# A change to a kernel

A Trainium2 kernel in raw Bass. Each change is traced through the code before it is run; then its result is given, and at the end why.

## The inputs

From the reference program:

~~~python
D_MODEL = 1024
BATCH = 1
SEQ = 256
DEPTH = 4
CHUNK = 64
N_MIXERS = 3
HEAD_DIM = 64
N_HEADS = D_MODEL // HEAD_DIM
D_FF = -(-8 * D_MODEL // (3 * 256)) * 256
RMS_EPS = 1e-6
ROPE_THETA = 10000.0
RW_DECAY_LORA = max(32, int(round(1.8 * D_MODEL ** 0.5 / 32)) * 32)
RW_AAA_LORA = max(32, int(round(1.8 * D_MODEL ** 0.5 / 32)) * 32)
RW_MV_LORA = max(32, int(round(1.3 * D_MODEL ** 0.5 / 32)) * 32)
RW_GATE_LORA = max(32, int(round(0.6 * D_MODEL ** 0.8 / 32)) * 32)
RW_GN_EPS = HEAD_DIM * 1e-5
SB_QBLOCK = 128
DS_TOPK_MAX = 256
DS_IDX_HEADS = 8
DS_IDX_DIM = 64
DS_QBLOCK = CHUNK
DS_IN_WIDTH = 3 * D_MODEL + DS_IDX_HEADS * DS_IDX_DIM + DS_IDX_DIM + DS_IDX_HEADS
N_RWKV = (DEPTH + 2) // 3
N_SB = (DEPTH + 1) // 3
N_DSA = DEPTH // 3
DEPTH_2 = 2
H_NA = 4
H_DIL = 6
H_GQ = 6
H_GKV = 2
NA_W = H_NA * HEAD_DIM
DIL_W = H_DIL * HEAD_DIM
GQ_W = H_GQ * HEAD_DIM
GKV_W = H_GKV * HEAD_DIM
D_MIX = NA_W + DIL_W + GQ_W
GRID_W = 64
NA_KH_MAX = 8
NA_KW = 16
def setup_inputs(seed=0):
    out = dict(first_inputs(seed))
    for name, value in second_inputs(seed + 1).items():
        if name != "x":
            out[name + "_2"] = value
    return out
def setup_inputs(seed=0):
    import zlib
    import numpy as np
    out = dict(_drawn_inputs(seed))
    spreads = {}
    factors = {'norm_ffn': 2.986,
     'rw_w1': 8.0,
     'rw_w2': 8.0,
     'rw_v0': 45.346,
     'rw_v1': 17.867,
     'rw_k_k': 4.075,
     'rw_ln_w': 5.504,
     'ds_q_norm': 8.0,
     'ds_k_norm': 8.0,
     'q_norm_g_2': 4.538,
     'k_norm_g_2': 4.429,
     'out_norm_g_2': 2.856,
     'norm2_g_2': 3.694,
     'conv_b_2': 5.477,
     'rw_v2': 6.867,
     'rpb_2': 3.196}
    for name, (base, spread) in spreads.items():
        noise = np.random.default_rng([zlib.crc32(name.encode()), seed]).standard_normal(out[name].shape)
        drawn = base * np.exp(spread * noise) if base else spread * noise
        out[name] = jnp.asarray(drawn.astype(out[name].dtype))
    for name, factor in factors.items():
        out[name] = (out[name] * factor).astype(out[name].dtype)
    return out
~~~

## The kernel

This version passes the check below. Parts that the changes do not touch are left out, as marked.

~~~python
import numpy as np
import concourse.bass as bass
from concourse import mybir
from contextlib import ExitStack, contextmanager
D, S, P = 1024, 256, 128
KT = D // P
NT = S // P
NH, HD = 16, 64
F_FF = 2816
FT = F_FF // P
CH = 64
N_SEL, IDX_HEADS = 64, 8
# ... lines 13 to 18 left out
FULL = [("rwkv", 0), ("ffn", 0), ("stick", 0), ("ffn", 1), ("dsa", 0), ("ffn", 2), ("rwkv", 1), ("ffn", 3),
        ("multi", 0), ("ffn", 4), ("multi", 1), ("ffn", 5)]
PROJ = {"rwkv": 24, "stick": 24, "dsa": 30, "multi": 24}
# ... lines 22 to 28 stand in the diff
               ("level0t", CH)] \
        + [(f"level{i}", CH) for i in range(6)]:
    TAB[_n] = (_at, _w)
    _at += _w
TAB_W = _at
FIRST_W = TAB["ident"][0]
VEC = {}
_at = 0
for _n, _w in ([(f"mix_g{i}", KT) for i in range(6)] + [(f"ffn_g{i}", KT) for i in range(6)]
# ... lines 38 to 42 left out
    VEC[_n] = (_at, _w)
    _at += _w
# ... lines 45 to 48 left out
class Steps:
    def __init__(self, eng, sem):
        self.eng, self.sem, self.n, self.off = eng, sem, 0, 0
    def did(self, ins):
        ins.then_inc(self.sem, 1)
        self.n += 1
    def settle(self):
        self.eng.wait_ge(self.sem, self.off + self.n)
    @contextmanager
    def repeat(self, count, per, first=0):
# ... lines 59 to 106 left out
def build_program(nc, layers, x_in, wa, wd, tab_in, vec_in, na_in, out):
# ... lines 108 to 113 left out
    with ctx:
        def sb(name, shape):
            return ctx.enter_context(nc.sbuf_tensor(name, shape, f32))
# ... lines 117 to 119 left out
        qkv = sb("qkv", [P, 32, S])
        vtok = sb("vtok", [P, NT, D])
        oT = sb("oT", [P, KT, S])
# ... lines 123 to 148 left out
        def T(name):
            a, w = TAB[name]
            return tab[:, a:a + w]
# ... lines 152 to 155 left out
        banks = ctx.enter_context(nc.psum_tensor("banks", [P, 8, 512], f32))
        B = [banks[:, i, :] for i in range(8)]
        sems = {}
        for n in ("const_loaded tab_loaded x_loaded x_added sq_ready ssum_ready std_ready h_ready a_used d_used "
# ... lines 160 to 163 left out
                  "nr_in nr_mm nr_std qk_ready idx_mm idx_relu idx_added na_loaded "
                  "on_sq on_sum on_std on_ready "
                  "xx_ready xm_ready lora1_mm lora1_hi lora1_ready lora2_mm lora2_ready kk_sq kk_sum kk_std kk_inv kk_spread kk_done "
# ... lines 167 to 173 stand in the diff
            sems[n] = ctx.enter_context(nc.semaphore(n))
        a_loaded = [ctx.enter_context(nc.semaphore(f"a_loaded{i}")) for i in range(4)]
        d_loaded = [ctx.enter_context(nc.semaphore(f"d_loaded{i}")) for i in range(2)]
        s = sems
        block = ctx.enter_context(nc.Block())
# ... lines 179 to 184 left out
        CHN = S // CH
# ... lines 186 to 196 left out
        scb, sck = [[by_parity(t) for t in level_part(what, 4096 // 2)] for what in range(2)]
# ... lines 198 to 201 left out
        def X_of(q, h, n, e):
            a = P * n + CH * e
            return X_[q][h, a:a + CH]
        def X_half(a, e):
            return X_[a // 2].rearrange("p (n e d) -> p e n d", n=KT, e=2)[:, e, :, :]
        def XT_of(q, h, n, t):
            a = P * n + CH * t
            return XT_[q][h, a:a + CH]
        def Q_of(q, h, n, t):
            a = 512 * t + CH * n
            return Q_[q][h, a:a + CH]
        bb_tok = hT[:, :, :].rearrange("p a b -> p (a b)")
        v_tok = planes[:, 7, :]
        kb_tok = ring_d[:, :, :].rearrange("p a b -> p (a b)")
        def token(t, c, h, n):
            a = KT * P * (c // 2) + P * n + h.start
            return t[half_of(c), a:a + HD]
        def half_of(c):
            return slice(HD * (c % 2), HD * (c % 2) + HD)
        cum = ring_d[:, :, :].rearrange("p a b -> p (a b)").rearrange("p (n t) -> p n t", n=KT)
        extra = dec[:, :, :].rearrange("p a b -> p (a b)")[:, 0:KT * S].rearrange("p (n t) -> p n t", n=KT)
        gate = vtok[:, :, :].rearrange("p a b -> p (a b)").rearrange("p (n t) -> p n t", n=KT)
# ... lines 224 to 230 stand in the diff
        def eight(t):
            return t.rearrange("p (n d) -> p n d", n=KT)
        def level_bank(i):
            return eight(B[i])
# ... lines 235 to 241 left out
        def chain_bank(c, what):
            return B[{"r": 6, "s": 6, "y": 7}[what]] if c < 2 else B[{"r": 6, "s": 0, "y": 7}[what]] if c == 2 \
                else B[1]
        def y_part(i):
# ... lines 246 to 257 stand in the diff
                pe.wait_ge(s["w_lo"], L["us"] + n + 1)
                return w_split[:, (u + n) % 4, :, :]
# ... lines 260 to 276 left out
            def gather(n):
                q = 32 * (n % 4)
                return mm(B[2][q:q + 32, n // 4 * S:(n // 4 + 1) * S], T("head_sum"), extra[:, n, :],
# ... lines 280 to 352 left out
            def each_head(count=KT):
                for n in range(count):
                    for e in range(2):
                        yield n, slice(HD * e, HD * e + HD)
            def other(h):
                return slice(HD, P) if h.start == 0 else slice(0, HD)
# ... lines 359 to 365 stand in the diff
                if i >= 8:
# ... lines 367 to 374 stand in the diff
            if L["idx"]:
                pe.wait_ge(s["v_final"], 1)
# ... lines 377 to 384 left out
            def score_part(a, i):
# ... lines 386 to 390 left out
                for m in range(4 * (i % 2), 4 * (i % 2) + 4):
                    for e in range(2):
                        h = slice(HD * e, HD * e + HD)
                        for c in (a, a + 1):
                            left = qkv[h, 8 + m, tok(c)] if i >= 2 else oT[h, m, tok(c)]
                            last = mm(b[half_of(c), e, m % 4, :], left, qkv[h, m:m + 25:24, tok(c)],
# ... lines 397 to 438 left out
            def level_update(a, lv):
# ... lines 440 to 443 left out
                for n, e, t, h, half in blocks():
                    last = mm(level_bank(e)[half, n, :], XT_of(a // 2, h, n, t), Q_of(a // 2, h, n, t),
                              start=True, stop=True)
                last.then_inc(s["xn_mm"], 1)
            def last_turned(a, g):
# ... lines 449 to 452 left out
                for n, e, t, h, half in blocks(4 * g, 4):
                    last = mm(b[h, n % 4, t, :], Q_of(a // 2, h, n, t), XT_of(a // 2, h, n, t), start=True, stop=True)
                last.then_inc(s[f"xt_mm{g}"], 1)
            def right(c, first=True, second=True):
                b, half = eight(chain_bank(c, "r")[:, :]), half_of(c)
                if first:
                    if c == 0:
                        pe.wait_ge(s["score_ready"], 10 * r + 9)
                    if c in (1, 2):
                        pe.wait_ge(s["st_ready"], 3 * r + c)
                    for n, h in each_head():
                        last = mm(b[h, n, :], sck[c // 2][half, h.start // HD, n, CH:2 * CH], token(v_tok, c, h, n),
                                  start=(n == 0), stop=(c == 0), skip_group_check=True)
# ... lines 466 to 472 stand in the diff
                                  start=False, stop=True, skip_group_check=True)
                if second:
                    last.then_inc(s["rhs_mm"], 1)
            def solve(c):
# ... lines 477 to 482 left out
                for n, h in each_head():
                    last = mm(b[half_of(c), h.start // HD, n, :], XT_of(c // 2, h, n, c % 2), rhs_[h, n, :],
                              start=True, stop=True)
                last.then_inc(s["u_mm"], 1)
# ... lines 487 to 508 stand in the diff
                              start=False, stop=True, skip_group_check=True)
# ... lines 510 to 539 stand in the diff
                w, x = w_split[:, (u + 30 + k) % 4, :, :], rw_o_split
                for m in range(KT):
                    o, ms = B[RW_OUT_BANKS[m // 2]][:, (m % 2) * S:(m % 2 + 1) * S], slice(m * P, (m + 1) * P)
                    mm(o, w[:, 0, ms], x[:, 0, k, :], start=(k == 0 and m % 2 == 0), stop=False, skip_group_check=True)
                    mm(o, w[:, 0, ms], x[:, 1, k, :], start=False, stop=False, skip_group_check=True)
                    last = mm(o, w[:, 1, ms], x[:, 0, k, :], start=False, stop=(k == KT - 1), skip_group_check=True)
# ... lines 546 to 548 left out
            def bonus_sum(i):
# ... lines 550 to 554 left out
                mm(B[6 + i % 2][:, :], T("head_ones"), sq[:, 2 * i:2 * i + 2, :].rearrange("p a b -> p (a b)"),
# ... lines 556 to 590 left out
            right(0)
# ... lines 592 to 595 left out
            outputs_known(0)
            turned_zero(2, 0)
            turned_zero(2, 1)
            state(0)
            level_update(2, 1)
            outputs(0)
            level_product(2, 2)
            right(1, second=False)
# ... lines 604 to 610 stand in the diff
            level_product(2, 3)
            level_turned(2, 2, 0)
            level_turned(2, 2, 1)
            outputs_known(1)
            level_update(2, 3)
            state(1)
            level_product(2, 4)
            level_turned(2, 3, 0)
            level_turned(2, 3, 1)
# ... lines 620 to 645 stand in the diff
                out_unit(k)
        def rwkv_act(act, L, A, hi, root_table, inverse_root, step):
            u, r, j = L["u"], L["rw"], L["idx"]
            def split(n):
                hi(L, n)
            def xm_hi(group, p):
# ... lines 652 to 658 left out
                A(x_split[group % 3][:, 0, 2 * p:2 * p + 2, :], work[:, 2 * (p % 2):2 * (p % 2) + 2, :], ACT.Copy)\
                    .then_inc(s["xm_hi"], 1)
            def evac(n, k, row):
                act.wait_ge(s["a_used"], u + n + 1)
                return A(qkv[:, row, :], B[4 + k % 4][:, 0:S], ACT.Copy).then_inc(s["proj_evac"], 1)
            for p in range(4):
                xm_hi(0, p)
            for n in range(8):
# ... lines 667 to 669 left out
                A(extra[:, n, :], B[4 + n % 4][:, 0:S], ACT.Square, scale=V(f"k_k_{j}", n)).then_inc(s["kk_sq"], 1)
# ... lines 671 to 682 left out
            A(work_r[:, 7, :], work[:, 4, :], ACT.Copy).then_inc(s["lora1_hi"], 1)
            split(11)
            split(12)
            def rates(n):
# ... lines 687 to 692 left out
                A(qkv[:, n, :], B[b + 1][:, cols], ACT.Sigmoid, bias=V(f"a0_{j}", n)).then_inc(s["lora2_ready"], 1)
# ... lines 694 to 731 left out
            A(work_r[0:rows, 7, :], work[0:rows, 6, :], ACT.Copy).then_inc(s["gate_hi"], 1)
# ... lines 733 to 736 left out
            def evac_r(n):
                k = 16 + n
                act.wait_ge(s["a_used"], u + (22 + n if n else 20) + 1)
                A(hT[:, n, :], B[4 + k % 4][:, 0:S], ACT.Copy).then_inc(s["proj_evac"], 1)
            evac_r(0)
            split(24)
            def gates(n):
# ... lines 744 to 754 left out
                A(gate[:, n, :], B[p][:, 0:S], ACT.Copy).then_inc(s["gate_ready"], 1)
# ... lines 756 to 772 left out
            def tokens(i):
# ... lines 774 to 777 left out
                A((v_tok, kb_tok, bb_tok)[k][:, a:a + 512], B[i % 4][:, :], ACT.Copy).then_inc(s["tok_ready"], 1)
            def copy_x(a, lv):
                act.wait_ge(s["xn_mm"], 4 * (2 * r + a // 2) + lv)
                for e in range(2):
                    A(X_half(a, e), level_bank(e), ACT.Copy).then_inc(s["xn_ready"], 1)
            def copy_turned(a, lv, g):
                q = 2 * r + a // 2
                act.wait_ge(s[f"xt_mm{g}"], 6 * q + lv + 1)
                A(stream(XT_[a // 2], g), turned_bank(g), ACT.Copy).then_inc(s[f"xtn_ready{g}"], 1)
            def copy_rhs(c):
                act.wait_ge(s["rhs_mm"], 4 * r + c + 1)
                A(rhs_, eight(chain_bank(c, "r")[:, :]), ACT.Copy).then_inc(s["rhs_ready"], 1)
            def copy_u(c):
# ... lines 791 to 810 stand in the diff
            def gain(n):
                A(extra[:, n, :], gate[:, n, :], ACT.Copy, scale=V(f"ln_w_{j}", n)).then_inc(s["gain_ready"], 1)
# ... lines 813 to 819 left out
            if j == 0:
                for h in range(2):
                    A(v_first[:, 4 * h:4 * h + 4, :].rearrange("p a b -> p (a b)"),
                      qkv[:, 16 + 4 * h:20 + 4 * h, :].rearrange("p a b -> p (a b)"), ACT.Copy)
# ... lines 824 to 830 left out
            copies_turned(0, 5)
            copy_rhs(0)
# ... lines 833 to 872 stand in the diff
                last.then_inc(s["o_hi"], 4)
            for n in range(2, KT):
                split(30 + n)
        def rwkv_dve(dve, L, v, step, lo, add_banks):
            r, j, u = L["rw"], L["idx"], L["u"]
            def scaled(h):
                step.settle()
# ... lines 880 to 882 left out
            def shifted(h):
                dve.wait_ge(s["h_raw"], 2 * r + h + 1)
                t, d = hT[:, 4 * h:4 * h + 4, :], sq[:, 4 * h:4 * h + 4, :]
                v.tensor_tensor(d[:, :, 1:S], t[:, :, 0:S - 1], t[:, :, 1:S], ALU.subtract)
# ... lines 887 to 1003 left out
            for h in range(2):
# ... lines 1005 to 1007 left out
                ins = v.tensor_tensor(half_rows(oT, h), rows(0, h), rows(24, h), ALU.mult)
# ... lines 1009 to 1072 left out
            def unit_lower(a, e):
                dve.wait_ge(s["score_ready"], 10 * r + (8 if a else 2))
                lt = scb[a // 2][:, e, :, CH:2 * CH]
                v.tensor_tensor(lt, lt, wide("eye", KT), ALU.add).then_inc(s["lt_ready"], 1)
# ... lines 1077 to 1080 left out
            def factor(a, lv):
                dve.wait_ge(s["lx_mm"], 5 * (2 * r + a // 2) + lv)
                for t in range(2):
                    v.tensor_tensor(eight(stream(Q_[a // 2], t)), level_bank(t), wide(f"level{lv}", KT), ALU.mult)                        .then_inc(s["q_ready"], 1)
            def u_other(c):
                dve.wait_ge(s["u_mm"], 4 * r + c + 1)
                v.tensor_scalar(u_[c // 2][half_of(c), 1, :, :], u_banks()[half_of(c), 1, :, :], -1.0, None, ALU.mult)\
                    .then_inc(s["u_side"], 1)
            def carry(c):
                dve.wait_ge(s["st_mm"], 3 * r + c + 1)
                v.tensor_tensor(state_, eight(chain_bank(c, "s")[:, :]),
                                factors[:, :, c:c + 1].broadcast_to([P, KT, CH]), ALU.mult).then_inc(s["st_ready"], 1)
            def bonus(i):
                dve.wait_ge(s["rk_sum"], 4 * r + i + 1)
                q2 = sq[:, 2 * i:2 * i + 2, :].rearrange("p a b -> p (a b)")
                v.tensor_tensor(q2, B[6 + i % 2][:, :], qkv[:, 16 + 2 * i:18 + 2 * i, :].rearrange("p a b -> p (a b)"),
                                ALU.mult).then_inc(s["bonus_ready"], 1)
            def gated(n):
# ... lines 1099 to 1118 stand in the diff
                dve.wait_ge(s["rw_hi"], 3 * r + c + 1)
                v.tensor_tensor(rw_o_split[:, 1, :, tok(c)], oT[:, :, tok(c)],
                                rw_o_split[:, 0, :, tok(c)].bitcast(f32), ALU.subtract)
            for i in (5, 7, 9, 11):
                tokens(i)
            keys, queries = slice(CH, 2 * CH), slice(0, CH)
# ... lines 1125 to 1149 left out
            u_other(0)
            factor(2, 1)
# ... lines 1152 to 1190 stand in the diff
                v.tensor_tensor(rw_o_split[:, 1, o, tok(3)], oT[:, o, tok(3)],
                                rw_o_split[:, 0, o, tok(3)].bitcast(f32), ALU.subtract).then_inc(s["o_ready"], 4)
            for n in range(2, KT):
                low(30 + n)
            add_banks(L, RW_OUT_BANKS)
# ... lines 1196 to 1200 left out
        def squared(i):
            return extra[:, i % 4, :]
        def gained_(i):
            return extra[:, 4 + i % 4, :]
# ... lines 1205 to 1244 left out
        def att_pe(pe, L, unit, norm):
# ... lines 1246 to 1331 left out
                        last = nc.tensor.transpose(B[3][:, b * P:(b + 1) * P], p_[:, b * P:(b + 1) * P], T("ident"))
# ... lines 1333 to 1337 left out
            def pv(t):
                pe.wait_ge(s["pt_ready"], H + 2 * t + 2)
                pv_free(t)
                for st in range(NT):
                    for e in range(2):
                        h = slice(HD * e, HD * e + HD)
                        a = P if kind == "dsa" and st else 0
                        last = mm(pv_bank(L, t)[h, a:S], v_pair(t)[:, st * P + HD * e:st * P + HD * e + HD],
                                  turned(e)[:, st * S:(st + 1) * S - a], start=(st == 0), stop=(st == NT - 1),
                                  skip_group_check=True)
# ... lines 1348 to 1400 left out
            def suffix(h):
# ... lines 1402 to 1407 left out
                mm(b[:, S:384], T("tri"), soft_(h)[:, S:384], start=True, stop=True,
                   skip_group_check=True).then_inc(s["suffix_done"], 1)
            def stick_pv(t):
# ... lines 1411 to 1413 left out
                for e in range(2):
                    h = slice(HD * e, HD * e + HD)
                    mm(o[h, :], v_pair(t)[:, HD * e:HD * e + HD], logit_(2 * t + e)[:, 0:S], start=True, stop=False,
                       skip_group_check=True)
# ... lines 1418 to 1473 left out
        def att_act(act, L, A, hi, root, step, inverse_root):
# ... lines 1475 to 1477 left out
            def norm_rope_in(i):
# ... lines 1479 to 1483 left out
                A(gained_(i), qkv[:, row, :], ACT.Copy, scale=V(gain, row)).then_inc(s["nr_in"], 1)
# ... lines 1485 to 1487 left out
            def copy_v(t):
                act.wait_ge(s["vtok_done"], L["vt"] + t + 1)
                A(v_pair(t), turn_bank(kind, t), ACT.Copy).then_inc(s["vtok_ready"], 1)
# ... lines 1491 to 1499 left out
            def copy_turned(t, e):
# ... lines 1501 to 1504 left out
                A(turned(e)[:, 0:w], B[3][:, 0:w], ACT.Copy).then_inc(s["pt_ready"], 1)
            def out_pair(t):
                act.wait_ge(s["pv_done"], 2 * L["pairs"] + 2 * t + 2)
                if kind == "multi":
                    A(sq[:, t, :], pv_bank(L, t), ACT.Square).then_inc(s["on_sq"], 1)
                    A(qkv[:, t, :], pv_bank(L, t), ACT.Copy).then_inc(s["ot_evac"], 1)
                else:
                    A(x_split[2][:, 0, t, :], pv_bank(L, t), ACT.Copy).then_inc(s["o_hi"], 1)
# ... lines 1513 to 1518 left out
            def segment_high(seg):
                for n in range(*SEGMENTS[seg]):
                    act.wait_ge(s["on_ready"], 8 * L["multis"] + n + 1)
                    A(x_split[2][:, 0, n, :], qkv[:, n, :], ACT.Copy).then_inc(s["o_hi"], 1)
# ... lines 1523 to 1606 left out
        def att_dve(dve, L, v, step, lo, rms_inverse, add_banks):
# ... lines 1608 to 1611 left out
            def evac(n):
# ... lines 1613 to 1615 left out
                v.tensor_tensor(qkv[:, row, :], unit_bank(n)[:, 0:S], inv_rms(), ALU.mult).then_inc(s["proj_evac"], 1)
# ... lines 1617 to 1628 left out
            def norm_rope(i):
                rope, row, t1 = rope_of(kind, i // 2), 8 * (i % 2) + i // 2, work[:, 6, :]
                x, dst = gained_(i), qkv[:, row, :]
                dve.wait_ge(s["nr_std"], H + i + 1)
                if rope:
# ... lines 1634 to 1639 left out
                    v.tensor_tensor(dst, t1, root_(i), ALU.mult).then_inc(s["qk_ready"], 1)
                else:
                    v.tensor_tensor(dst, x, root_(i), ALU.mult).then_inc(s["qk_ready"], 1)
# ... lines 1643 to 1694 left out
            def normed(h):
                dve.wait_ge(s["e_ready"], H + h + 1)
                r_ = small[:, 8 + 2 * (h % 2):10 + 2 * (h % 2)]
                step.did(v.reciprocal(r_, small[:, 32 + 2 * (h % 4):34 + 2 * (h % 4)]))
                step.settle()
                for qt in range(NT):
                    p_ = probs(h // 2, h % 2)[:, keys_of(kind, qt)]
                    last = v.tensor_scalar(p_, p_, r_[:, qt:qt + 1], None, ALU.mult)
                last.then_inc(s["pn_ready"], 1)
            def out_low(t):
                dve.wait_ge(s["o_hi"], M + t + 1)
                o = qkv[:, t, :] if kind == "multi" else pv_bank(L, t)
                v.tensor_tensor(x_split[2][:, 1, t, :], o, x_split[2][:, 0, t, :].bitcast(f32),
                                ALU.subtract).then_inc(s["o_ready"], 1)
# ... lines 1709 to 1718 left out
            def masked(h):
# ... lines 1720 to 1722 left out
                v.scalar_tensor_tensor(out=logit_(h), in0=B[h % 2][:, 0:384], scalar=HD ** -0.5,
                                       in1=T("stick_neg"), op0=ALU.mult, op1=ALU.add).then_inc(s["zm_ready"], 1)
# ... lines 1725 to 1728 left out
            def logit(h):
                dve.wait_ge(s["suffix_done"], h + 1)
                v.tensor_tensor(logit_(h), logit_(h), B[2 + h % 2][:, 0:384], ALU.subtract).then_inc(s["lg_ready"], 1)
# ... lines 1732 to 1805 left out
        def att_pool(pool, L):
            def times_cos(n):
                i = n - (5 if L["kind"] == "dsa" else 0)
                rope = rope_of(L["kind"], i // 2) if i >= 0 else "0"
                if rope:
                    x = gained_(i) if i >= 0 else qkv[:, 28 - (5 - n) % 5, :]
                    pool.wait_ge(s["nr_mm"], L["tiles"] + n + 1)
                    nc.gpsimd.tensor_tensor(x, x, T("cos" + rope), ALU.mult).then_inc(s["cos_ready"], 1)
# ... lines 1814 to 1820 left out
        def _(sp):
# ... lines 1822 to 1830 left out
            for L in plan:
                n_units_here = UNITS[L["kind"]]
                if L["kind"] == "ffn":
                    def two_tiles(i, first):
# ... lines 1835 to 1839 left out
                        for j in range(2):
                            if first and plan[L["part"] - 1]["kind"] == "rwkv":
                                sp.wait_ge(s["o_raw"], 5 * plan[L["part"] - 1]["rw"] + 5)
# ... lines 1843 to 1864 left out
        def _(pe):
# ... lines 1866 to 1891 left out
            def unit(L, n, i, dst, x, skipped=0, ready=None):
                pe.wait_ge(s["w_lo"], i * 4 + (L["us"] + n - skipped + 1))
                product(dst, w_split[:, (L["u"] + n) % 4, :, :], x, ready).then_inc(s["a_used"], 1)
# ... lines 1895 to 1947 left out
        def _(act):
# ... lines 1949 to 1952 left out
            def hi(L, n, i=0, skipped=0):
# ... lines 1954 to 1957 left out
                A(w_split[:, u % 4, 0, :], ring_a[:, u % 4, :], ACT.Copy).then_inc(s["w_hi"], 1)
            def root_table():
                nc.scalar.preload_act_table_set("natural_log_exp_and_others")
            def inverse_root(dst, src, bias, scale, sem):
                step.did(A(dst, src, ACT.Ln, bias=bias, scale=scale))
                step.settle()
                A(dst, dst, ACT.Exp, scale=-0.5).then_inc(sem, 1)
            def norm(L):
# ... lines 1966 to 1971 left out
                for k in range(KT):
                    act.wait_ge(s["x_added"], 8 * m + k + 1)
                    if L["kind"] == "rwkv":
                        A(sq[:, k, :], xT[:, k, :], ACT.Square).then_inc(s["sq_ready"], 1)
                    else:
                        A(h_split[:, 0, k, :], xT[:, k, :], ACT.Copy, scale=V(gain_of(L), k)).then_inc(s["h_hi"], 1)
# ... lines 1978 to 1988 left out
            def squares(b):
                x2, q2 = [t[:, 2 * b:2 * b + 2, :].rearrange("p a b -> p (a b)") for t in (xT, sq)]
                A(q2, x2, ACT.Square).then_inc(s["squared"], 1)
# ... lines 1992 to 1994 left out
            def ffn(L):
                f, u = L["d"] // FT, L["u"]
                def tile_pair(i, final):
                    for q in range(2):
# ... lines 1999 to 2005 left out
                        if final and q:
                            A(d_last[:, 0, :], ring_d[:, q, :], ACT.Copy).then_inc(s["dn_hi"], 1)
                        else:
                            if f or not isinstance(i, int) or i:
                                act.wait_ge(s["d_used"], i * 2 + (L["d"] + q - 1))
                            A(d_split[:, q, 0, :], ring_d[:, q, :], ACT.Copy).then_inc(s["dn_hi"], 1)
# ... lines 2012 to 2019 left out
                        A(a_[:, 0, :], work[:, 2 * q + 1, :], ACT.Copy).then_inc(s["act_hi"], 1)
# ... lines 2021 to 2033 left out
        def _(dve):
# ... lines 2035 to 2040 left out
            def lo(L, n, i=0, skipped=0):
                u = L["u"] + n
                dve.wait_ge(s["w_hi"], i * 4 + (L["us"] + n - skipped + 1))
                v.tensor_tensor(w_split[:, u % 4, 1, :], ring_a[:, u % 4, :], w_split[:, u % 4, 0, :].bitcast(f32),
                                ALU.subtract).then_inc(s["w_lo"], 1)
            def rms_inverse(L):
                dve.wait_ge(s["std_ready"], L["part"] + 1)
            def norm(L):
                if L["part"] == 0:
                    for b in range(1, 4):
# ... lines 2051 to 2053 left out
                        ins = v.tensor_tensor(sq[:, 0:2, :], sq[:, 0:2, :], sq[:, 2 * b:2 * b + 2, :], ALU.add)
# ... lines 2055 to 2071 left out
            def add_squares(L):
                for b in range(1, 4):
# ... lines 2074 to 2076 left out
                    ins = v.tensor_tensor(sq[:, 0:2, :], sq[:, 0:2, :], sq[:, 2 * b:2 * b + 2, :], ALU.add)
# ... lines 2078 to 2085 left out
            def ffn(L):
# ... lines 2087 to 2089 left out
                def tile_pair(i, final):
                    for q in range(2):
# ... lines 2092 to 2098 left out
                        v.tensor_tensor(dd[:, 1, :], ring_d[:, q, :], dd[:, 0, :].bitcast(f32),
                                        ALU.subtract).then_inc(s["dn_lo"], 1)
# ... lines 2101 to 2167 left out
        @block.gpsimd
# ... lines 2169 to 2178 left out
def constants():
    t = np.zeros((P, TAB_W), np.float32)
    def put(name, a):
        o, w = TAB[name]
        t[:, o:o + w] = a
    i = np.arange(P)
    put("ident", np.eye(P))
    put("ones", 1.0)
    put("tri", i[:, None] >= i[None, :])
# ... lines 2188 to 2193 stand in the diff
    def rotation(half, base_rows):
        m = np.zeros((P, P), np.float32)
        for o in base_rows:
            for d in range(half):
                m[o + d + half, o + d] = -1.0
                m[o + d, o + d + half] = 1.0
        return m
    put("rot0", rotation(32, [0, 64]))
    put("rot1", rotation(8, [0, 64]))
    put("rot2", rotation(16, [0, 32, 64, 96]))
# ... lines 2204 to 2207 left out
    half = np.arange(32, dtype=np.float32) / np.float32(32)
    ang0 = pos[None, :] * (np.float32(1.0) / (np.float32(10000.0) ** half)).astype(np.float32)[:, None]
    d = i % HD
    put("cos0", np.cos(ang0)[d % 32])
    put("sin0", np.sin(ang0)[d % 32])
    ang1 = pos[None, :] * inv(500000.0, 16)[:, None]
    put("cos1", np.where((d < 16)[:, None], np.cos(ang1)[d % 8], 1.0))
# ... lines 2215 to 2255 left out
def layout(layers, I):
    A, Dn = [], []
# ... lines 2258 to 2294 left out
    def put(name, a):
        o, w = VEC[name]
        vec[:, o:o + w] = a
# ... lines 2298 to 2342 left out
~~~

## The check

Each version is built for the chip and then run in the instruction-level simulator with its race detector on. The run must end, and the outputs must be finite and agree with the reference within bounds. A version can fail by a data race, a semaphore race, a deadlock, NaN or inf, wrong values, a read of memory that it has not written, or a refusal by the build. The simulator fills memory that was never written with NaN and refuses most reads of bytes that still belong to an earlier tile.

## Change 1, to the kernel above

~~~diff
--- before.py
+++ after.py
@@ -22,7 +22,7 @@
 UNITS = {"rwkv": 38, "stick": 32, "dsa": 38, "multi": 32, "ffn": 44}
 TAB = {}
 _at = 0
-for _n, _w in [("ones", P), ("eps", 1), ("gn_eps", 1), ("ident", P), ("tri", P), ("head_ones", P), ("head_mean", P),
+for _n, _w in [("ones", P), ("eps", 1), ("gn_eps", 1), ("ident", P), ("tri", P), ("head_ones", P), ("head_mean", P), ("centre", P),
                ("rot0", P), ("rot1", P), ("rot2", P), ("cos0", S), ("sin0", S), ("cos1", S), ("sin1", S),
                ("cos2", S), ("sin2", S), ("stick_neg", 3 * P), ("visible", 3 * P), ("dilated", 2 * S),
                ("scan_keep", S), ("rw_mask", 2 * CH), ("head_sum", 32), ("head_back", P), ("eye", CH),
@@ -167,7 +167,7 @@
                   "cum_done dec_ready dec_edge k_done bb_done kb_done rq_done a_read ka_rest kf_ready v1_mm gate_hi gate_in gate_mm gate_ready v_scaled "
                   "v_final rk_ready rk_sum bonus_ready gain_ready tok_mm tok_ready score_mm score_ready lt_ready tok_side parts_done "
                   "lz_mm lx_mm q_ready xn_mm xn_ready xt_mm0 xt_mm1 xtn_ready0 xtn_ready1 "
-                  "rhs_mm rhs_ready u_mm u_ready u_side st_mm st_ready y_mm y_ready gn_mu gn_c gn_sq gn_var gn_std "
+                  "rhs_mm rhs_ready u_mm u_ready u_side st_mm st_ready y_mm y_read gn_sq gn_var gn_std "
                   "o_raw rw_hi "
                   "w_hi w_lo dn_hi dn_lo h_raw h_hi act_raw act_hi xm_raw xm_hi  o_hi o_ready "
                   "gu_ready down_done squared squares_summed first_summed out_done wi_mm wi_ready").split():
@@ -224,7 +224,9 @@
         kk_sums = work[:, 5:7, :].rearrange("p a b -> p (a b)")
         def rows64(a):
             return work[:, a:a + 2, :].rearrange("p a b -> p (a b)").rearrange("p (n d) -> p n d", n=KT)
-        rhs_, state_, gn_t = rows64(0), rows64(4), rows64(6)
+        rhs_, state_, squares_ = rows64(0), rows64(4), (rows64(2), rows64(6))
+        def squares_of(i):
+            return squares_[min(i, 3) % 2]
         factors = small[:, 0:32].rearrange("p (n c) -> p n c", n=KT)
         def tok(c):
             return slice(c * CH, (c + 1) * CH)
@@ -246,12 +248,12 @@
             if i < 3:
                 return eight(chain_bank(i, "y")[:, :]), slice(0, KT), tok(i)
             n = slice(4 * (i - 3), 4 * (i - 3) + 4)
-            return eight(B[2 if i == 3 else 0][:, :])[:, n, :], n, tok(3)
+            return eight(B[2 if i == 3 else 3][:, :])[:, n, :], n, tok(3)
         def y_of(c, h, n):
-            return eight(chain_bank(c, "y")[:, :])[h, n, :] if c < 3 else eight(B[2 if n < 4 else 0][:, :])[h, n, :]
+            return eight(chain_bank(c, "y")[:, :])[h, n, :] if c < 3 else eight(B[2 if n < 4 else 3][:, :])[h, n, :]
         def half_rows(t, h):
             return t[:, 4 * h:4 * h + 4, :].rearrange("p a b -> p (a b)").rearrange("p (m t) -> p m t", t=CH)
-        RW_OUT_BANKS = (4, 3, 5, 6)
+        RW_OUT_BANKS = (4, 0, 5, 6)
         def rwkv_pe(pe, L, product):
             mm, u, r = nc.tensor.matmul, L["u"], L["rw"]
             def split_of(n):
@@ -359,7 +361,7 @@
             def ident_of(h):
                 return T("ident")[h, h]
             def parted(k):
-                pe.wait_ge(s["parts_done"], 8 * r + k)
+                pe.wait_ge(s["parts_done"], 9 * r + k)
             def to_tokens(i):
                 if i >= 4:
                     pe.wait_ge(s["tok_ready"], 8 * r + (i - 2 if i < 8 else i // 2 + 1))
@@ -367,8 +369,11 @@
                     pe.wait_ge(s["tok_side"], 4 * r + (i - 6) // 2)
                 t = slice(P * (i % 4 // 2), P * (i % 4 // 2) + P)
                 for n in range(KT):
-                    block = (qkv[:, 16 + n, t], qkv[:, 8 + n, t], oT[:, n, t])[i // 4]
-                    last = nc.tensor.transpose(B[i % 4 + n // 4][:, P * (n % 4):P * (n % 4) + P], block, T("ident"))
+                    dst = B[i % 4 + n // 4][:, P * (n % 4):P * (n % 4) + P]
+                    if i < 4:
+                        last = mm(dst, qkv[:, 16 + n, t], T("centre"), start=True, stop=True)
+                    else:
+                        last = nc.tensor.transpose(dst, (qkv[:, 8 + n, t], oT[:, n, t])[i // 8], T("ident"))
                     if n % 4 == 3:
                         last.then_inc(s["tok_mm"], 1)
             pe.wait_ge(s["gate_ready"], 8 * r + 8)
@@ -466,7 +471,7 @@
                     if c:
                         last.then_inc(s["parts_done"], 1)
                 if c and second:
-                    parted((1, 4, 7)[c - 1])
+                    parted((1, 4, 6)[c - 1])
                     pe.wait_ge(s["st_ready"], 3 * r + c)
                     for n, h in each_head():
                         last = mm(b[h, n, :], qkv[h, 24 + n, tok(c)], state_[h, n, :],
@@ -487,22 +492,43 @@
             def known_u(c):
                 pe.wait_ge(s["u_ready"], 4 * r + c + 1)
                 pe.wait_ge(s["u_side"], 4 * r + c + 1)
+            def output_values(c, n, h, start=False):
+                half = half_of(c)
+                return mm(y_of(c, h, n), token(v_tok, c, h, n), sck[c // 2][half, h.start // HD, n, 0:CH],
+                          start=start, stop=False, skip_group_check=True)
+            def output_state(c, n, h, start=False):
+                return mm(y_of(c, h, n), state_[h, n, :], qkv[h, n, tok(c)], start=start, stop=False,
+                          skip_group_check=True)
             def outputs_known(c):
-                half = half_of(c)
-                if c in (1, 2):
+                if c:
                     pe.wait_ge(s["gn_std"], 5 * r + c)
-                if c:
                     for n, h in each_head():
-                        last = mm(y_of(c, h, n), state_[h, n, :], qkv[h, n, tok(c)],
-                                  start=(n == 0 or (c == 3 and n == 4)), stop=False, skip_group_check=True)
+                        last = output_state(c, n, h, n == 0)
                     last.then_inc(s["parts_done"], 1)
-                    parted((2, 5, 8)[c - 1])
+                    parted(2)
                 for n, h in each_head():
-                    mm(y_of(c, h, n), token(v_tok, c, h, n), sck[c // 2][half, h.start // HD, n, 0:CH],
-                       start=(c == 0 and n == 0), stop=False, skip_group_check=True)
+                    output_values(c, n, h, c == 0 and n == 0)
+            def known_state(c):
+                pe.wait_ge(s["gn_std"], 5 * r + c)
+                for n, h in each_head():
+                    last = output_state(c, n, h, n == 0)
+                last.then_inc(s["parts_done"], 1)
+            def both_values(c):
+                parted(7)
+                for n, h in each_head():
+                    output_values(c, n, h)
+                    last = output_values(c + 1, n, h, n in (0, 4))
+                last.then_inc(s["parts_done"], 1)
+            def last_state(c):
+                parted(8)
+                for n, h in each_head():
+                    last = output_state(c, n, h)
+                last.then_inc(s["parts_done"], 1)
             def outputs(c):
                 half = half_of(c)
                 known_u(c)
+                if c == 3:
+                    parted(9)
                 for n, h in each_head():
                     e = h.start // HD
                     last = mm(y_of(c, h, n), u_[c // 2][half, e, n, :], scb[c // 2][half, e, n, 0:CH],
@@ -510,30 +536,43 @@
                     if c == 3 and n == 3 and h.start:
                         last.then_inc(s["y_mm"], 1)
                 last.then_inc(s["y_mm"], 1)
-            def state(c):
+            def state_start(c):
+                b = eight(chain_bank(c, "s")[:, :])
+                for n, h in each_head():
+                    last = mm(b[h, n, :], ident_of(h), state_[h, n, :], start=(n == 0), stop=False,
+                              skip_group_check=True)
+                last.then_inc(s["parts_done"], 1)
+            def state_values(c, n, h, start=False):
+                b = eight(chain_bank(c, "s")[:, :])
+                return mm(b[h, n, :], token(kb_tok, c, h, n), token(v_tok, c, h, n), start=start,
+                          stop=False, skip_group_check=True)
+            def state_end(c):
                 b, half = eight(chain_bank(c, "s")[:, :]), half_of(c)
-                if c:
-                    for n, h in each_head():
-                        last = mm(b[h, n, :], ident_of(h), state_[h, n, :], start=(n == 0), stop=False,
-                                  skip_group_check=True)
-                    last.then_inc(s["parts_done"], 1)
-                    parted((3, 6)[c - 1])
-                for n, h in each_head():
-                    mm(b[h, n, :], token(kb_tok, c, h, n), token(v_tok, c, h, n), start=(c == 0 and n == 0),
-                       stop=False, skip_group_check=True)
                 known_u(c)
                 for n, h in each_head():
                     last = mm(b[h, n, :], token(bb_tok, c, h, n), u_[c // 2][half, h.start // HD, n, :],
                               start=False, stop=True, skip_group_check=True)
                 last.then_inc(s["st_mm"], 1)
-            def head_mean(i):
-                b, n, t = y_part(i)
-                pe.wait_ge(s["y_ready"], 5 * r + i + 1)
-                mm(b, T("head_mean"), oT[:, n, t], start=True, stop=True).then_inc(s["gn_mu"], 1)
+            def state(c):
+                if c:
+                    state_start(c)
+                    parted(3)
+                for n, h in each_head():
+                    state_values(c, n, h, c == 0 and n == 0)
+                state_end(c)
+            def state_and_right(c):
+                b, half = eight(chain_bank(c + 1, "r")[:, :]), half_of(c + 1)
+                parted(5)
+                for n, h in each_head():
+                    state_values(c, n, h)
+                    last = mm(b[h, n, :], sck[c // 2][half, h.start // HD, n, CH:2 * CH], token(v_tok, c + 1, h, n),
+                              start=(n == 0), stop=False, skip_group_check=True)
+                last.then_inc(s["parts_done"], 1)
             def head_square(i):
                 b, n, t = y_part(i)
                 pe.wait_ge(s["gn_sq"], 5 * r + i + 1)
-                mm(b, T("head_mean"), gn_t[:, n, :], start=True, stop=True).then_inc(s["gn_var"], 1)
+                pe.wait_ge(s["y_read"], 5 * r + i + 1)
+                mm(b, T("head_mean"), squares_of(i)[:, n, :], start=True, stop=True).then_inc(s["gn_var"], 1)
             def out_unit(k):
                 pe.wait_ge(s["w_lo"], L["us"] + 30 + k + 1)
                 pe.wait_ge(s["o_ready"], 8 * L["mixers"] + k + 1)
@@ -604,7 +643,6 @@
             level_turned(2, 1, 0)
             level_turned(2, 1, 1)
             right(1, first=False)
-            head_mean(0)
             level_update(2, 2)
             head_square(0)
             solve(1)
@@ -620,26 +658,24 @@
             outputs(1)
             right(2)
             level_update(2, 4)
-            head_mean(1)
             level_product(2, 5)
             level_turned(2, 4, 0)
             level_turned(2, 4, 1)
             head_square(1)
             last_turned(2, 0)
             last_turned(2, 1)
+            state_start(2)
+            state_and_right(2)
             solve(2)
-            outputs_known(2)
-            state(2)
-            right(3, second=False)
+            known_state(2)
+            state_end(2)
+            both_values(2)
+            right(3, first=False)
             outputs(2)
-            right(3, first=False)
-            head_mean(2)
             solve(3)
-            outputs_known(3)
+            last_state(3)
+            outputs(3)
             head_square(2)
-            outputs(3)
-            head_mean(3)
-            head_mean(4)
             head_square(3)
             head_square(4)
             for k in range(KT):
@@ -791,20 +827,16 @@
                 act.wait_ge(s["u_mm"], 4 * r + c + 1)
                 A(u_[c // 2][half_of(c), 0, :, :], u_banks()[half_of(c), 0, :, :], ACT.Copy, scale=-1.0)\
                     .then_inc(s["u_ready"], 1)
-            def copy_y(i):
+            def square(i):
                 b, n, t = y_part(i)
                 act.wait_ge(s["y_mm"], 5 * r + i + 1)
-                A(oT[:, n, t], b, ACT.Copy).then_inc(s["y_ready"], 1)
-            def centred_square(i):
-                b, n, t = y_part(i)
-                act.wait_ge(s["gn_c"], 5 * r + i + 1)
-                if i:
-                    act.wait_ge(s["o_raw"], 5 * r + min(i, 3))
-                A(gn_t[:, n, :], oT[:, n, t], ACT.Square).then_inc(s["gn_sq"], 1)
+                if i > 1:
+                    act.wait_ge(s["o_raw"], 5 * r + min(i, 3) - 1)
+                A(squares_of(i)[:, n, :], b, ACT.Square).then_inc(s["gn_sq"], 1)
             def deviation(i):
                 b, n, t = y_part(i)
                 act.wait_ge(s["gn_var"], 5 * r + i + 1)
-                inverse_root(gn_t[:, n, :], b, T("gn_eps"), 1.0, s["gn_std"])
+                inverse_root(squares_of(i)[:, n, :], b, T("gn_eps"), 1.0, s["gn_std"])
             def o_high(c):
                 act.wait_ge(s["o_raw"], 5 * r + c + 1)
                 A(rw_o_split[:, 0, :, tok(c)], oT[:, :, tok(c)], ACT.Copy).then_inc(s["rw_hi"], 1)
@@ -833,40 +865,35 @@
             copy_u(0)
             copies_turned(2, 0)
             copy_x(2, 1)
-            copy_y(0)
+            square(0)
             copies_turned(2, 1)
             copy_rhs(1)
-            centred_square(0)
             copy_x(2, 2)
             deviation(0)
             copy_u(1)
             copies_turned(2, 2)
             copy_x(2, 3)
             copies_turned(2, 3)
-            copy_y(1)
+            square(1)
             copy_rhs(2)
             copy_x(2, 4)
-            centred_square(1)
             copies_turned(2, 4)
             deviation(1)
             copies_turned(2, 5)
             split(30)
             o_high(0)
             copy_u(2)
-            copy_y(2)
-            copy_rhs(3)
             o_high(1)
             split(31)
-            centred_square(2)
+            copy_rhs(3)
+            square(2)
             copy_u(3)
+            square(3)
+            square(4)
             deviation(2)
-            copy_y(3)
-            copy_y(4)
-            o_high(2)
-            centred_square(3)
-            centred_square(4)
             deviation(3)
             deviation(4)
+            o_high(2)
             for h in range(2):
                 act.wait_ge(s["o_raw"], 5 * r + 4 + h)
                 last = A(rw_o_split[:, 0, 4 * h:4 * h + 4, tok(3)], oT[:, 4 * h:4 * h + 4, tok(3)], ACT.Copy)
@@ -1099,20 +1126,16 @@
                 dve.wait_ge(s["bonus_ready"], 4 * r + n // 2 + 1)
                 step.did(v.scalar_tensor_tensor(out=sq[:, n, :], in0=sq[:, n, :], scalar=V(f"ln_b_{j}", n),
                                                 in1=gate[:, n, :], op0=ALU.add, op1=ALU.mult))
-            def centre(i):
-                b, n, t = y_part(i)
-                dve.wait_ge(s["gn_mu"], 5 * r + i + 1)
-                v.tensor_tensor(oT[:, n, t], oT[:, n, t], b, ALU.subtract).then_inc(s["gn_c"], 1)
             def gained(i):
                 b, n, t = y_part(i)
-                dve.wait_ge(s["gn_sq"], 5 * r + i + 1)
+                dve.wait_ge(s["y_mm"], 5 * r + i + 1)
                 dve.wait_ge(s["gain_ready"], 8 * r + 8)
-                step.did(v.tensor_tensor(oT[:, n, t], oT[:, n, t], extra[:, n, t], ALU.mult))
+                v.tensor_tensor(oT[:, n, t], b, extra[:, n, t], ALU.mult).then_inc(s["y_read"], 1)
             def normed(i):
                 b, n, t = y_part(i)
                 dve.wait_ge(s["gn_std"], 5 * r + i + 1)
-                step.settle()
-                step.did(v.tensor_tensor(oT[:, n, t], oT[:, n, t], gn_t[:, n, :], ALU.mult))
+                dve.wait_ge(s["y_read"], 5 * r + i + 1)
+                step.did(v.tensor_tensor(oT[:, n, t], oT[:, n, t], squares_of(i)[:, n, :], ALU.mult))
                 step.settle()
                 v.tensor_tensor(oT[:, n, t], oT[:, n, t], sq[:, n, t], ALU.add).then_inc(s["o_raw"], 1)
             def o_low_of(c):
@@ -1152,39 +1175,34 @@
             gated(0)
             gated(1)
             carry(0)
+            gained(0)
             gated(2)
             gated(3)
             factor(2, 2)
             for n in range(4, 8):
                 gated(n)
-            centre(0)
-            gained(0)
             u_other(1)
             factor(2, 3)
             normed(0)
             carry(1)
             factor(2, 4)
-            centre(1)
+            gained(1)
             factor(2, 5)
-            gained(1)
             u_other(2)
+            normed(1)
             low(30)
+            carry(2)
             o_low_of(0)
-            normed(1)
-            carry(2)
-            centre(2)
+            gained(2)
             u_other(3)
-            gained(2)
             o_low_of(1)
             low(31)
-            normed(2)
-            centre(3)
-            centre(4)
-            o_low_of(2)
             gained(3)
             gained(4)
+            normed(2)
             normed(3)
             normed(4)
+            o_low_of(2)
             for h in range(2):
                 dve.wait_ge(s["o_hi"], 8 * L["mixers"] + 4 * h + 4)
                 o = slice(4 * h, 4 * h + 4)
@@ -2188,6 +2206,7 @@
     same = i[:, None] // HD == i[None, :] // HD
     put("head_ones", same)
     put("head_mean", same / HD)
+    put("centre", np.eye(P) - same / HD)
     own = np.arange(32)[None, :] == i[:, None] // HD
     put("head_sum", own)
     put("head_back", i[:, None] % 32 == i[None, :] // HD)
~~~

### Trace

1. Hunks in order.
   - TAB gains `("centre", P)`, 128 columns (512 B per partition).
   - Semaphores `y_ready gn_mu gn_c` go; `y_read` comes.
   - `gn_t` becomes `squares_ = (rows64(2), rows64(6))` in `work`.
   - `y_part`/`y_of` move the second half (n from 4 on) of the last quarter from bank 0 to bank 3; `RW_OUT_BANKS` becomes (4, 0, 5, 6).
   - `parted` counts 9 per layer; `to_tokens` uses a matmul with `centre` for i < 4.
   - `right` waits (1, 4, 6). PE output and state helpers are split and reordered.
   - ACT: `square` replaces `copy_y` and `centred_square`.
   - DVE: `gained` reads PSUM, and `centre` goes.
   - `constants` fills `centre`.

2. Is centring v valid? `mm(dst, qkv[:, 16 + n, t], T("centre"))` gives v.T @ (I - same/64), which is v in token form with each head's mean removed over its value dimension. The right-hand sides, u, the state's free axis and y are linear in `v_tok` along that axis, so y has zero mean per head. Its variance is then `head_mean` of y squared. `bonus` still reads the uncentred rows `qkv[:, 16 + 2 * i:...]`, and `v_first` copies the same rows. The values agree up to fp32 rounding.

3. Index `[i // 8]`: i = 4..7 gives 0 (`qkv[:, 8 + n]`), and i = 8..11 gives 1 (`oT`). The old `[i // 4]` gave the same operands. The four `start=True` blocks of a bank do not accumulate, so clearing one another's bits is harmless. A 128x128 fp32 matmul into PSUM is legal.

4. `parts_done`, run by hand with r = 0:
   - `right(1, second=False)` 1; `outputs_known(1)` 2, then `parted(2)`.
   - `state_start(1)` 3, `parted(3)`; `right(2)` 4, `parted(4)`.
   - `state_start(2)` 5, `parted(5)`; `state_and_right(2)` 6.
   - `known_state(2)` 7, `parted(7)`; `both_values(2)` 8.
   - `right(3, first=False)` waits for 6.
   - `last_state(3)` waits for 8 and makes 9; `outputs(3)` waits for 9.

   The total is 9, matching `9 * r + k`. Every change inside a bank between state rows `h` and token rows `half_of(c)` has a completed wait before it.

5. Start bits. `both_values(2)` gives chunk 2 `start=False`, after `known_state(2)` opened bank 7 at n = 0. Chunk 3 starts at n in (0, 4) for both heads: one clear per bank and head half, the halves being different quadrants. The two value streams use different row tiles (0:64 and 64:128) but different banks (7 against 2/3). `last_state` and `outputs(3)` only accumulate. Bank 1 opens once in `state_and_right`, with `half_of(c + 1)` and `sck[1]`, which are correct for chunk 3.

6. Do banks 0 and 1 still hold level data at `state_start(2)`? Their last reader is `factor(2, 5)`. `last_turned` consumes `Q_of` on the PE before `state_start(2)`; its wait is left out, but the data it needs is that factor's output. Banks 2/3 at `both_values`: `solve(2)` needs `XT_of(1, ...)`, the result of `copies_turned(2, 5)`. The definition of `turned_bank` and the waits of `solve` are left out.

7. Output bank 0: `carry(2)` reads it and increments `st_ready`. `right(3, first=False)` waits for 3 before `out_unit` is reached. Bank 3 ends with `deviation(4)`. The next layer's first bank is left out.

8. `squares_of`: i = 0, 2 use rows 2:4; i = 1, 3, 4 use rows 6:8, with 3 and 4 on disjoint n. `square(2)` waits for `o_raw` 1 and `square(3)` for 2, so `normed(0)` and `normed(1)` have read their buffers. rhs takes rows 0:2 and state 4:6, so there is no overlap among these views. Other users of rows 2:4 at this time are not printed.

9. Removed waits. `normed` lost its first `settle()`, which covered `gained`; `dve.wait_ge(s["y_read"], 5 * r + i + 1)` covers it instead. `head_square` overwrites the y bank only after both `gn_sq` and `y_read`, so both readers have finished. `known_state(2)` waits for `gn_std` 2, which follows that `head_square(1)`.

10. `gained(i)` and `square(i)` both wait only for `y_mm`, and both read the same bank: bank 7 for i = 0. Nothing orders ACT against DVE. The Trainium skill's PSUM page states that a ScalarE read and a VectorE read of one bank and quadrant at once raise `PSUM_COLLISION` on silicon. Neither access writes, so the bytes have no read-write or write-write race. In `copy_u` and `u_other` the engines take separate banks (`copy_u` index 0, `u_other` index 1), so those passing lines do not show whether the detector reports two reads. This stays open as the main exposure.

11. Does any cycle of waits form?
    - The first turn is `square(0)` and `gained(0)` on `y_mm` 1, then `head_square(0)`, `deviation(0)`, `normed(0)`, `carry(1)`. PE reaches `right(2)` (`st_ready` 2) after issuing `state(1)`.
    - In the middle, `head_square(1)` needs `y_read` 2. DVE reaches `gained(1)` after `factor(2, 4)`, whose product PE has issued.
    - After `solve(2)`, ACT passes `o_high(0)` and reaches `copy_u(2)`. DVE does `u_other(2)`, then `normed(1)` on `gn_std` 2, then `carry(2)` on `st_mm` 3.
    - `o_high(1)` needs `normed(1)`, then `copy_rhs(3)` follows. PE `solve(3)` needs that copy, and `outputs(2)` precedes it.
    - At the end, `square(2)` uses `y_mm` 3, `copy_u(3)` uses `u_mm` 4, `outputs(3)` gives 4 and 5, then squares, `head_square` 2..4, deviations and norms.

    All of these advance. The `gain` calls are not in the printed ACT tail from `copy_u(0)` on, so they come before it.

12. State overwrite. `carry(2)` writes `state_` after `st_mm` 3. `known_state(2)` and `state_start(2)` are earlier matmuls, and the skill says matmuls complete in program order. `last_state(3)` follows the `st_ready` 3 wait.

13. Weighing. The algebra, the count of 9, the banks and the buffers close on printed lines. The riskiest new access is the unordered pair of PSUM reads by `square` and `gained`. Against a later write it is closed by `pe.wait_ge(s["y_read"], 5 * r + i + 1)` beside the `gn_sq` wait, but not against a check of simultaneous reads. The forecast is a pass, with a PSUM bank conflict as the chief alternative.

Verdict before the run: it passes the check (chance of passing: 62 in 100).

### Result

The version failed with a data race.

~~~text
PsumBankConflict: PSUM bank conflict (core 0): DVE READ(banks) and the earlier Activation READ(banks) both use PSUM bank 7, partitions 0-31, and nothing orders them: the earlier instruction is Activation instruction #186 and engine DVE is only synchronized with Activation instructions through #183.
Prior Instruction I-14507 : ACT Activation wait:S[y_mm]>=1 out=[dt.float32@work_set+512:[[2048, 128], [1, 512]]] in=[dt.float32@banks_set+3584:[[4096, 128], [1, 512]], 0, 1, 0] func=ActivationFunctionType.Square  update:S[gn_sq]++1
Current Instruction I-17827 : DVE TensorTensor wait:S[gain_ready]>=8 out=[dt.float32@oT_set:[[2048, 128], [256, 8], [1, 64]]] in=[dt.float32@banks_set+3584:[[4096, 128], [1, 512]], dt.float32@dec_set:[[2080, 128], [256, 8], [1, 64]]] op=AluOpType.mult  update:S[y_read]++1
~~~

## Trying a fix

Step 10 found this. ACT I-14507 (#186) is `square(0)`, DVE I-17827 is `gained(0)`; both read bank 7, and DVE is synchronized only through #183. `gained` must wait for `gn_sq`, the square's completion; the same helper covers every later bank.

~~~diff
--- before.py
+++ after.py
@@ -1129,5 +1129,5 @@
             def gained(i):
                 b, n, t = y_part(i)
-                dve.wait_ge(s["y_mm"], 5 * r + i + 1)
+                dve.wait_ge(s["gn_sq"], 5 * r + i + 1)
                 dve.wait_ge(s["gain_ready"], 8 * r + 8)
                 v.tensor_tensor(oT[:, n, t], b, extra[:, n, t], ALU.mult).then_inc(s["y_read"], 1)
~~~

`square(i)` waits for `y_mm` and then raises `gn_sq`, so the new wait orders both the matmul and the ACT read, with unchanged counts. No cycle appears: `square(2)` needs `o_raw` 1 and `square(3)` needs 2, both given before the matching `gained`; `copy_rhs(3)` needs `carry(2)`, also earlier. The risk is a second fault hidden in left-out users of rows 2:4 of `work` or in the bank waits. Chance of passing: 77 in 100.

The patched version passed the check.

The pass confirms that waiting for `gn_sq` orders the two reads and that no further fault stops this check. The wait cures the fault and adds only the order that the bank rule needs. It gives up the chance for `gained(i)` to read while `square(i)` reads the same bank, an overlap that was never legal. All else in change 1 stays, and the check asks for no other mend. The patched version was not run on a chip.

## Why change 1 failed

The rule is in the message and in the Trainium skill's PSUM page: two engines must be ordered on one bank and quadrant, reads against reads included. In the passing kernel `centre(0)` touched y's bank only after `gn_mu`, which `head_mean(0)` raised after `y_ready`, and `gained` read only `oT` and `extra`.

A chip is exposed too: when the reads overlap, the page gives `PSUM_COLLISION`, status 1004 and mostly wrong data. This kernel on a chip: not run.

The trace in hindsight. Step 10 found the exact pair, the bank and the deciding rule, and left open whether the checker reports two reads. Its sentence "Neither access writes, so the bytes have no read-write or write-write race" is true of the bytes but does not answer a rule about banks. The run reported this bank conflict as a data race. Step 13 forecast a pass while granting that nothing closed the pair.

The printed code was enough. `square(i)` and `gained(i)` share one `y_mm` value and one `y_part(i)`, and `copy_y`, `gn_mu` and `y_ready`, which had kept ACT and DVE apart there, are removed by the diff. The diff also replaces the `gn_sq` wait of `gained` with the `y_mm` wait. Step 9, on removed waits, does not list that one, and the patch puts it back.

Step 10 says that the two helpers wait only for `y_mm`. That is not exact: `gained` also waits for `gain_ready`, and `square(i)` waits for `o_raw` when i is above 1. Neither wait orders one read after the other.

Step 13 says that the banks and the buffers close on printed lines. Steps 6 to 8 had named left-out waits, the next layer's first bank and other users of rows 2:4, so that claim was too strong.

Step 10 also cited `copy_u` and `u_other` as using separate banks. The lines show only indices 0 and 1 of `u_banks()`, whose definition is left out, so the separation is not shown. Its conclusion, that separate banks leave the detector's view of two reads unknown, was sound, and was a reason to doubt the pass.

The count of nine `parts_done` increments in step 4 recounts correctly. The patched version leaves those waits and the buffers of step 8 as they were, and it passed.

To carry over. When a change lets two engines access one PSUM bank and quadrant, look for an order between the two accesses, even when both only read. A shared producer semaphore is not enough, because it orders each reader after the producer and not the readers against each other. Accesses to different banks or different quadrants need no such order.
